# A change to a kernel

A Trainium2 kernel in raw Bass. Each change is traced through the code before it is run; then its result is given, and at the end why.

## The inputs

From the reference program:

~~~python
D_MODEL = 1024
BATCH = 1
SEQ = 256
DEPTH = 1
N_META = 16
CONV_W = D_MODEL // 2
CONV_GROUPS = 8
LRU_W = D_MODEL // 2
LRU_HEADS = 8
D_MIX = CONV_W + LRU_W
D_IN = 2 * CONV_W + 2 * LRU_W
CONV_K = 31
LRU_CONV_K = 4
RG_C = 8.0
N_EXPERTS = 32
TOP_K = 4
D_EXPERT = D_MODEL
SWIGLU_ALPHA = 1.702
SWIGLU_LIMIT = 7.0
NORM_EPS = 1e-6
LN_EPS = 1e-5
kernel_name = "hymba_conformer_rglru_moe_block"
_drawn_inputs = setup_inputs
def setup_inputs(seed: int = 0) -> dict:
    key = jax.random.key(seed)
    ks = jax.random.split(key, 24)
    f32 = jnp.float32
    L = DEPTH
    nrm = lambda k, shape, fan_in: jax.random.normal(k, shape, f32) * (fan_in ** -0.5)
    small = lambda k, shape, s=0.02: jax.random.normal(k, shape, f32) * s
    blk = LRU_W // LRU_HEADS
    u = jax.random.uniform(ks[14], (L, LRU_W), f32, 0.9, 0.999)
    a0 = u ** (1.0 / RG_C)
    lam = jnp.log(a0) - jnp.log1p(-a0)
    return {
        "x": jax.random.normal(ks[0], (BATCH, SEQ, D_MODEL), f32),
        "meta_tokens": jax.random.normal(ks[1], (N_META, D_MODEL), f32),
        "g_mix": 1.0 + small(ks[2], (L, D_MODEL)),
        "w_in": nrm(ks[3], (L, D_MODEL, D_IN), D_MODEL),
        "conv_dw_w": nrm(ks[4], (L, CONV_K, CONV_W), CONV_K),
        "conv_dw_b": small(ks[5], (L, CONV_W)),
        "conv_ln_g": 1.0 + small(ks[6], (L, CONV_W)),
        "conv_ln_b": small(ks[7], (L, CONV_W)),
        "lru_conv_w": nrm(ks[8], (L, LRU_CONV_K, LRU_W), LRU_CONV_K),
        "lru_conv_b": small(ks[9], (L, LRU_W)),
        "lru_wa": nrm(ks[10], (L, LRU_HEADS, blk, blk), blk),
        "lru_ba": small(ks[11], (L, LRU_W)),
        "lru_wx": nrm(ks[12], (L, LRU_HEADS, blk, blk), blk),
        "lru_bx": small(ks[13], (L, LRU_W)),
        "lru_lambda": lam,
        "w_out": nrm(ks[15], (L, D_MIX, D_MODEL), D_MIX),
        "g_ffn": 1.0 + small(ks[16], (L, D_MODEL)),
        "w_router": nrm(ks[17], (L, D_MODEL, N_EXPERTS), D_MODEL),
        "b_router": small(ks[18], (L, N_EXPERTS), 0.01),
        "w_gate_up": nrm(ks[19], (L, N_EXPERTS, D_MODEL, 2 * D_EXPERT), D_MODEL),
        "b_gate_up": small(ks[20], (L, N_EXPERTS, 2 * D_EXPERT)),
        "w_down": nrm(ks[21], (L, N_EXPERTS, D_EXPERT, D_MODEL), D_EXPERT),
        "b_down": small(ks[22], (L, N_EXPERTS, D_MODEL)),
        "g_final": 1.0 + small(ks[23], (D_MODEL,)),
    }
def setup_inputs(seed=0):
    import zlib
    import numpy as np
    out = dict(_drawn_inputs(seed))
    spreads = {}
    factors = {'lru_ba': 14.985, 'lru_bx': 10.75, 'b_gate_up': 5.563, 'b_down': 6.398, 'g_final': 8.45}
    for name, (base, spread) in spreads.items():
        noise = np.random.default_rng([zlib.crc32(name.encode()), seed]).standard_normal(out[name].shape)
        drawn = base * np.exp(spread * noise) if base else spread * noise
        out[name] = __import__('jax').numpy.asarray(drawn.astype(out[name].dtype))
    for name, factor in factors.items():
        out[name] = (out[name] * factor).astype(out[name].dtype)
    return out
~~~

## The kernel

This version passes the check below. Parts that the changes do not touch are left out, as marked.

~~~python
import concourse.bass as bass
from concourse import mybir
from concourse.alu_op_type import AluOpType as ALU
from contextlib import ExitStack
import numpy as np
f32 = mybir.dt.float32
bf16 = mybir.dt.bfloat16
i32 = mybir.dt.int32
ACT = mybir.ActivationFunctionType
AX = mybir.AxisListType
P = 128
D = 1024
KD = D // P
META = 16
SEQ = 256
# ... lines 16 to 18 left out
CC = CW // P
# ... lines 20 to 23 left out
NE = 32
TOPK = 4
F2 = 2 * D
SLOTS = 64
# ... lines 28 to 59 left out
def build(nc, x, meta, g_mix, w_in, cdw, cdb, clg, clb, lcw, lcb, lwa, lba, lwx, lbx, lam,
          w_out, g_ffn, w_router, b_router, w_gu, b_gu, w_dn, b_dn, g_final, const, out):
    ctx = ExitStack()
    with ctx:
        def sb(name, cols, dt=f32):
            return ctx.enter_context(nc.sbuf_tensor(name, [P, cols], dt))
        def sem(name):
            return ctx.enter_context(nc.semaphore(name))
        gu_ring = ctx.enter_context(nc.sbuf_tensor("gu_ring", [P, 2, KD, F2], f32))
        dn_ring = ctx.enter_context(nc.sbuf_tensor("dn_ring", [P, 2, KD, D], f32))
        xh = ctx.enter_context(nc.sbuf_tensor("xh", [P, TT, D], f32))
        reg3 = sb("reg3", KD * T)
        reg4 = sb("reg4", CC * 302 + T)
        bgu = sb("bgu", 512)
# ... lines 74 to 85 left out
        early = dn_ring[:, 0, :, :].rearrange("p k n -> p (k n)")
        xg = early[:, 0:KD * T].rearrange("p (k t) -> p k t", k=KD)
        rb = early[:, KD * T:(KD + 1) * T]
        gate0 = early[:, (KD + 1) * T:(KD + 2) * T]
        o = 4 * D
        uT = early[:, o:o + KD * T].rearrange("p (k t) -> p k t", k=KD)
        sq_scr = early[:, o:o + 2 * D]
        o += KD * T
        yc = early[:, o:o + CC * SEQ].rearrange("p (c t) -> p c t", c=CC)
        o += CC * SEQ
# ... lines 96 to 101 stand in the diff
        metah = gu_ring[0:META, 1, KD - 1, 0:D]
        vrow = gu_ring[0:NV, 1, KD - 2, 0:CW]
        grow = gu_ring[0:NG, 1, KD - 2, CW:CW + P]
        o = 0
        gpad = reg4[:, o:o + CC * 302].rearrange("p (c t) -> p c t", c=CC)
        o += CC * 302
        sig = reg4[:, o:o + T]
        lnsq = gpad[:, :, 0:SEQ]
        mixl = lnsq
        bdiag = xh[:, 0, :].rearrange("p (c n) -> p c n", c=2 * CC)
        dg = yc[:, 0, :].rearrange("p (t n) -> p t n", t=TT)
# ... lines 113 to 130 left out
        last_sigm = gu_ring[:, 1, 4, 0:512]
# ... lines 132 to 140 left out
        selb = small(SLOTS)
# ... lines 142 to 169 left out
        top32 = slice(3 * NE, P)
# ... lines 171 to 184 left out
        outb = gu_ring[:, 1, 2, :].rearrange("p (t d) -> p t d", t=TT)
        sqb = gu_ring[:, 1, 3, :].rearrange("p (t d) -> p t d", t=TT)
        pair = [ctx.enter_context(nc.psum_tensor(f"bank{i}", [P, 1024], f32)) for i in range(2)]
        bank = [pair[i // 2][:, 512 * (i % 2):512 * (i % 2) + 512] for i in range(4)]
        bank += [ctx.enter_context(nc.psum_tensor(f"bank{i}", [P, 512], f32)) for i in range(4, 8)]
        accb = [[bank[0], bank[1]], [bank[2], bank[3]]]
        gub = [bank[4], bank[5]]
# ... lines 192 to 200 left out
            return colv[:, c * NV + v:c * NV + v + 1]
        def gcol(k):
            return colv[:, CC * NV + k:CC * NV + k + 1]
        id_in, x_in, meta_in = sem("id_in"), [sem("x_in0"), sem("x_in1")], sem("meta_in")
        g_in, lam_in, vec_in, cst_in = sem("g_in"), sem("lam_in"), sem("vec_in"), sem("cst_in")
        tri_ok, selb_ok = sem("tri_ok"), sem("selb_ok")
        lruw_in, route_in, bgu_in = sem("lruw_in"), sem("route_in"), sem("bgu_in")
        win_in = [[sem(f"win_in{p}_{b}") for b in range(2)] for p in range(2 + (KD - 2) // 2)]
        wout_in = [sem(f"wout_in{j}") for j in range(4)]
        gu_in = [[sem(f"gu_in{s}_{j}") for j in range(GP)] for s in range(2)]
# ... lines 211 to 216 stand in the diff
        wout_used = sem("wout_used")
        dv = sem("dve_step")
        bd_zero, wr_ok = sem("bd_zero"), sem("wr_ok")
        set_ok, g_ps, g_ok, vecT, vec_ok = sem("set_ok"), sem("g_ps"), sem("g_ok"), sem("vecT"), sem("vec_ok")
        sq0_ok, ms_ok, rt_ok, dg_ok, rb_ps = sem("sq0_ok"), sem("ms_ok"), sem("rt_ok"), sem("dg_ok"), sem("rb_ps")
        xT_ps, xT_dve, xT_act, uT_ok = sem("xT_ps"), sem("xT_dve"), sem("xT_act"), sem("uT_ok")
        zg_ps, z_ps, zg_act, z_dve, zx_act, zr_act = (sem(n) for n in ("zg_ps", "z_ps", "zg_act", "z_dve", "zx_act", "zr_act"))
        tap_act, rx_zero = sem("tap_act"), sem("rx_zero")
        prod_act, sum_pool = sem("prod_act"), sem("sum_pool")
        sp_act, sp_pool = sem("sp_act"), sem("sp_pool")
        lu_ok, lg_ps, lg_act, lr_act, la_act = sem("lu_ok"), sem("lg_ps"), sem("lg_act"), sem("lr_act"), sem("la_act")
        sq_ok, rinv_ok = sem("sq_ok"), sem("rinv_ok")
        yc_ok, mean_ps, xc_ok, sq2_ok, var_ps = (sem(n) for n in ("yc_ok", "mean_ps", "xc_ok", "sq2_ok", "var_ps"))
        lns_ok, yn_ok = sem("lns_ok"), sem("yn_ok")
        mixc_ok, mixl_ok, h_ps, h_ok = sem("mixc_ok"), sem("mixl_ok"), sem("h_ps"), sem("h_ok")
        hsq_ok, lgp_ps, lgT_ok, lgn_ps = sem("hsq_ok"), sem("lgp_ps"), sem("lgT_ok"), sem("lgn_ps")
        rt2_ok, rinv2_ok, back_ps, xn_ok = sem("rt2_ok"), sem("rinv2_ok"), sem("back_ps"), sem("xn_ok")
        ex_in, ex_ok, mask_ok, pos_ps = sem("ex_in"), sem("ex_ok"), sem("mask_ok"), sem("pos_ps")
        x_dve, x_pe, fx_ok, q_ok = sem("x_dve"), sem("x_pe"), sem("fx_ok"), sem("q_ok")
        oh_ok, gath_ps, xg_ok = sem("oh_ok"), sem("gath_ps"), sem("xg_ok")
        xgc_ok, xgT_ps = sem("xgc_ok"), sem("xgT_ps")
        first_ps, first_ok, sqs_ok = sem("first_ps"), sem("first_ok"), sem("sqs_ok")
        glu_ok, gu_read, sg_ok, act_ok = sem("glu_ok"), sem("gu_read"), sem("sg_ok"), sem("act_ok")
        gT_ps, gT_ok, aT_ps, aT_ok = sem("gT_ps"), sem("gT_ok"), sem("aT_ps"), sem("aT_ok")
        y_ps, y_ok = sem("y_ps"), sem("y_ok")
        tail_in, gfin_in, fin_dve, fin_sq, fin_ev, bd_ps, ms3_ok, rt3_ok, inv3_ok, out_ok, out_act, out_done = (
            sem(n) for n in ("tail_in", "gfin_in", "fin_dve", "fin_sq", "fin_ev", "bd_ps", "ms3_ok", "rt3_ok", "inv3_ok",
                             "out_ok", "out_act", "out_done"))
# ... lines 245 to 251 stand in the diff
            return gu_v[e, :, PK * F2 * j:PK * F2 * (j + 1)]
        def gu_half(s, j):
            return gu_ring[:, s, 4 * j:4 * j + 4, :].rearrange("p k n -> p (k n)")
# ... lines 255 to 265 stand in the diff
            first = p - p % 2
            both = gu_ring[:, 0, first:first + 2, :].rearrange("p a f -> p (a f)").rearrange("p (k b n) -> p k b n", k=KD, b=2)
            return both[:, :, :, P * (p % 2):P * (p % 2 + 1)]
        def win_sem(p, b):
            return win_in[p if p < 2 else 1 + p // 2][b]
        vec_rows = [(V_CW, 16, cdw[0, 0:16, :]), (V_CW + 16, TAPS - 16, cdw[0, 16:TAPS, :]), (V_CB, 1, cdb), (V_LG, 1, clg), (V_LB, 1, clb), (V_LW, LTAPS, lcw[0]),
                    (V_LCB, 1, lcb), (V_BA, 1, lba), (V_BX, 1, lbx)]
        block = ctx.enter_context(nc.Block())
        @block.sync
        def _(sp):
            sp.dma_start(cst[:, C_ID:C_ID + P], const[:, C_ID:C_ID + P]).then_inc(id_in, 16)
# ... lines 277 to 282 left out
            def win_pair(p):
                both = gu_ring[:, 0, p:p + 2, :].rearrange("p a f -> p (a f)").rearrange("p (k b n) -> p k b n", k=KD, b=2)
                for b in (1, 0):
                    src = w_in_v[:, :, 2 * (p // CC) + b, p % CC:p % CC + 2, :].rearrange("p k c n -> p k (c n)")
                    sp.dma_start(both[:, :, b, :], src).then_inc(win_sem(p, b), 16)
            win_single(0)
            for r, n, src in vec_rows:
                sp.dma_start(vrow[r:r + n, :], src).then_inc(vec_in, 16)
# ... lines 291 to 299 left out
            for w, src in enumerate((lwa, lwx)):
                s4 = src[0].rearrange("(c h) i j -> h i c j", h=2)
                for h in range(2):
                    sp.dma_start(bdiag[64 * h:64 * h + 64, CC * w:CC * (w + 1), 64 * h:64 * h + 64], s4[h]).then_inc(lruw_in, 16)
            wout_load(1)
            first_load(0)
            sp.dma_start(wr, w_router[0].rearrange("(k p) e -> p k e", p=P)).then_inc(route_in, 16)
            sp.dma_start(brow, b_router[0].partition_broadcast(P)).then_inc(route_in, 16)
            sp.dma_start(gffn[:, :], g_ffn[0].rearrange("(p k) -> p k", p=P)).then_inc(route_in, 16)
            first_load(1)
            sp.dma_start(cst[:, P:], const[:, P:C_COLS]).then_inc(cst_in, 16)
# ... lines 311 to 320 stand in the diff
            first_load(3)
            for b in range(2):
                sp.dma_start(tails[64 + 32 * b:96 + 32 * b, :], b_dn[0, :, 512 * b:512 * b + 512]).then_inc(tail_in, 16)
            sp.dma_start(gfin_rows, g_final.rearrange("(b n) -> b n", b=2)).then_inc(gfin_in, 16)
            def gu_quarters(s, e, free):
                for j in range(GP):
                    sp.wait_ge(gu_used[s], free[j])
                    sp.dma_start(gu_slot(s, j), gu_rows(e, j)).then_inc(gu_in[s][j], 16)
            def gu_single_rows(e):
                for j in range(GP):
                    k = PK * j
                    if j == 0:
                        for b in range(2):
                            sp.wait_ge(row_used, b + 1)
                            sp.dma_start(half_row(gu_ring[:, 1, 0, :], b), half_row(gu_v[e, :, 0:F2], b)).then_inc(row_in[0], 16)
                    else:
                        sp.wait_ge(row_used, j + 2)
                        sp.dma_start(gu_ring[:, 1, k, :], gu_v[e, :, F2 * k:F2 * (k + 1)]).then_inc(row_in[j], 16)
                    sp.wait_ge(gu_used[1], j + 1)
                    sp.dma_start(gu_ring[:, 1, k + 1, :], gu_v[e, :, F2 * (k + 1):F2 * (k + 2)]).then_inc(gu_in[1][j], 16)
            def gu_part(s, e, free, j):
                sp.wait_ge(gu_used[s], free + j)
                sp.dma_start(gu_half(s, j), gu_half_rows(e, j)).then_inc(guh_in[s][j], 16)
            def gu_load(s, e, free):
                for j in range(2):
                    gu_part(s, e, free, j)
            def dn_load(s, e, done):
                sp.wait_ge(dn_used, done + 1)
# ... lines 349 to 354 stand in the diff
            sp.wait_ge(z_ps, 1)
            dn_piece(0, 1, 0, 4, dq_in[0][0])
            def second_load(j):
                sp.dma_start(gu_slot(0, j), gu_rows(1, j)).then_inc(gu_in[0][j], 16)
            sp.wait_ge(z_ps, CC + 2)
            second_load(2)
            sp.wait_ge(z_ps, KD)
            second_load(3)
            dn_piece(0, 1, 4, 6, dq_in[0][2])
            sp.wait_ge(mixl_ok, 2)
            second_load(0)
            sp.wait_ge(wout_used, 2)
            dn_piece(1, 0, 0, 4, dq_in[1][0])
            sp.wait_ge(tri_ok, 2)
# ... lines 369 to 380 left out
            dn_piece(1, 2, 2, 4, dq_in[1][1])
            sp.wait_ge(row_used, GP + 4)
            dn_piece(1, 2, 4, 6, dq_in[1][2])
            sp.wait_ge(y_ps, 1)
            dn_piece(1, 2, 6, 8, dq_in[1][3])
            gu_quarters(0, 3, (1, 2, 3, 4))
            dn_load(0, 3, 1)
            gu_quarters(1, 4, (5, 6, 7, 8))
            dn_load(1, 4, 2)
            gu_load(0, 5, 5)
# ... lines 391 to 399 stand in the diff
            sp.wait_ge(dn_used, NE - 2)
            dn_piece(0, NE - 1, 0, 1, dq_in[0][0])
            dn_piece(0, NE - 1, 1, 2, row_in[1])
            dn_piece(0, NE - 1, 2, 4, dq_in[0][1])
            sp.wait_ge(y_ps, NE - 2)
            dn_piece(0, NE - 1, 4, 6, dq_in[0][2])
            dn_piece(0, NE - 1, 6, 7, dq_in[0][3])
            dn_piece(0, NE - 1, 7, 8, row_in[2])
            sp.wait_ge(q_ok, 1)
            n_x = sp.value_load(qi[0:1, XCOLS:XCOLS + 1], min_val=0, max_val=XCOLS - 1)
            with sp.If(n_x > 0):
                with sp.Fori(0, n_x) as q:
                    e = sp.value_load(qi[0:1, bass.ds(q, 1)], min_val=0, max_val=NE - 1)
                    gu_load(0, e, q * 2 + (NE + 1))
                    dn_load(0, e, q + (NE - 1))
            for i, (t, b) in enumerate(((0, 0), (0, 1), (1, 1))):
                h = slice(512 * b, 512 * b + 512)
# ... lines 417 to 420 left out
        def _(pool):
            G = nc.gpsimd
            done = [0]
            def after(ins):
                done[0] += 1
                ins.then_inc(sp_pool, 1)
                pool.wait_ge(sp_pool, done[0])
            pool.wait_ge(lam_in, 16)
            after(G.tensor_scalar(spt[3], lamc, -1.0, 0.0, ALU.mult, ALU.max))
            after(G.tensor_scalar(spt[2], lamc, 0.0, None, ALU.max))
            after(G.tensor_tensor(spt[0], spt[3], spt[2], ALU.add))
            pool.wait_ge(xT_ps, KD)
            pool.wait_ge(dg_ok, 1)
            G.memset(bdiag[:, :, :], 0.0).then_inc(bd_zero, 1)
# ... lines 435 to 444 left out
            after(G.tensor_tensor(spt[1], spt[1], spt[2], ALU.mult))
            after(G.tensor_tensor(spt[2], spt[1], spt[1], ALU.mult))
            after(G.tensor_scalar(spt[0], spt[2], 1.0 / 17, None, ALU.mult))
            for d in (15, 13, 11, 9, 7, 5, 3):
                after(G.tensor_scalar(spt[0], spt[0], 1.0 / d, None, ALU.add))
                after(G.tensor_tensor(spt[0], spt[0], spt[2], ALU.mult))
            after(G.tensor_scalar(spt[0], spt[0], 2.0, 2.0, ALU.mult, ALU.add))
            after(G.tensor_tensor(spt[0], spt[0], spt[1], ALU.mult))
            after(G.tensor_tensor(spt[0], spt[0], spt[3], ALU.add))
            after(G.tensor_scalar(sp2, spt[0], 2.0, None, ALU.mult))
            assert done[0] == SP_DONE
            pool.wait_ge(vec_ok, 1)
            for b, half in ((V_BA, hba), (V_BX, hbx)):
                ins = G.tensor_scalar(half, colv[:, 0:CC * NV].rearrange("p (c n) -> p c n", c=CC)[:, :, b], 0.5, None, ALU.mult)
            ins.then_inc(vec_ok, 1)
            pool.wait_ge(route_in, 48)
            pool.wait_ge(g_ok, 1)
            for k in range(KD):
# ... lines 463 to 468 stand in the diff
        def _(act):
            act.dma_start(metah, meta).then_inc(meta_in, 16)
            for r, row in enumerate((g_mix, g_ffn)):
                act.dma_start(grow[KD * r:KD * (r + 1), :], row[0].rearrange("(k n) -> k n", k=KD)).then_inc(g_in, 16)
            act.dma_start(lamc, lam[0].rearrange("(c p) -> p c", p=P), allow_slow_non_contiguous=True).then_inc(lam_in, 16)
            act.wait_ge(set_ok, 1)
            nc.scalar.activation(tiny[:, 38:39], one_col, ACT.Sqrt)
            act.wait_ge(meta_in, 16)
            nc.scalar.activation(early[0:META, 3 * D:4 * D], metah, ACT.Square, accum_out=ssq[0:META, 2:3]).then_inc(sq0_ok, 1)
            act.wait_ge(x_in[1], 16)
            nc.scalar.activation(sq_scr[:, D:2 * D], xh[:, 1, :], ACT.Square, accum_out=ssq[:, 1:2]).then_inc(sq0_ok, 1)
# ... lines 480 to 504 left out
            def first_tap(c, k, out):
                src = gpad[:, c, META + k:META + k + SEQ]
                if k:
                    nc.scalar.activation(out, src, ACT.Copy, scale=col(V_CW + k, c)).then_inc(tap_act, 1)
                else:
                    nc.scalar.activation(out, src, ACT.Identity, scale=col(V_CW, c), bias=col(V_CB, c)).then_inc(tap_act, 1)
# ... lines 511 to 580 left out
            nc.scalar.activation(std2, lgn[:, :, NE], ACT.Sqrt, scale=1.0 / D, bias=eps_col).then_inc(rt2_ok, 1)
            act.wait_ge(rinv2_ok, 1)
            for c in (slice(0, 2), slice(2, 4)):
# ... lines 584 to 594 left out
            def expert(n):
                act.wait_ge(glu_ok, n + 1)
                nc.scalar.activation(sigm, xglu, ACT.Sigmoid, scale=1.702).then_inc(sg_ok, 1)
                gather_copy(n + 1)
                act.wait_ge(gT_ps, n + 1)
                nc.scalar.activation(gT, gub[1][:, 0:SEQ], ACT.Copy).then_inc(gT_ok, 1)
                act.wait_ge(aT_ps, n + 1)
                nc.scalar.activation(actT, gub[0][:, :], ACT.Copy).then_inc(aT_ok, 1)
                act.wait_ge(y_ps, n + 1)
                nc.scalar.activation(yv, db[:, :], ACT.Copy).then_inc(y_ok, 1)
            expert(0)
            with act.Fori(1, NE - 2) as n:
                expert(n)
# ... lines 608 to 610 left out
            def gates_copy(n):
                act.wait_ge(gT_ps, n + 1)
                nc.scalar.activation(gT, gub[1][:, 0:SEQ], ACT.Copy).then_inc(gT_ok, 1)
            def act_copy(n):
                act.wait_ge(aT_ps, n + 1)
                nc.scalar.activation(actT, gub[0][:, :], ACT.Copy).then_inc(aT_ok, 1)
# ... lines 617 to 622 left out
            nc.scalar.activation(last_actT, gub[0][:, :], ACT.Copy).then_inc(aT_ok, 1)
            act.wait_ge(y_ps, NE - 1)
# ... lines 625 to 628 left out
            with act.If(n_x > 0):
                gather_copy(NE)
                with act.Fori(0, n_x) as q:
                    expert(q + NE)
# ... lines 633 to 635 left out
            def root(t):
                act.wait_ge(fin_sq, t + 1)
                nc.scalar.activation(rstd3[:, t:t + 1], ssq3[:, t:t + 1], ACT.Sqrt, scale=1.0 / D, bias=eps_col).then_inc(rt3_ok, 1)
# ... lines 639 to 650 left out
        def _(v):
# ... lines 652 to 672 left out
            V.tensor_tensor_reduce(out=sq_scr[:, 0:D], in0=xh[:, 0, :], in1=xh[:, 0, :], scale=1.0, scalar=0.0,
# ... lines 674 to 683 left out
            V.tensor_scalar(rstd, ssq, 1.0 / D, NEG_EPS, ALU.mult, ALU.add).then_inc(ms_ok, 1)
# ... lines 685 to 720 left out
            def taps(c, first, count):
                for k in range(first, first + count):
# ... lines 723 to 816 left out
            def select(n):
                V.tensor_scalar(selb, ones[:, 0:SLOTS], selt[:, bass.ds(n, 1)], None, ALU.mult).then_inc(selb_ok, 1)
# ... lines 819 to 846 left out
            c9 = slice(0, CAND)
# ... lines 848 to 874 left out
            def list_places():
                v.wait_ge(x_pe, 2)
                V.tensor_copy(fx[c9, 1:2], db[c9, 1:2]).then_inc(fx_ok, 1)
                for i in range(3):
                    r = slice(NE * i, NE * i + NE)
# ... lines 880 to 885 left out
            def expert(n, s, freed, between=None, more=True, sigm=sigm):
                if more:
                    one_hot(n + 1)
                for t in range(TT):
                    ins = V.tensor_scalar(wonehot[:, t, :].rearrange("p (h s) -> p h s", h=2), slot_no.unsqueeze(1).to_broadcast([P, 2, SLOTS]), post[:, t, bass.ds(n, 1)], gatet[:, t, bass.ds(n, 1)], ALU.is_equal, ALU.mult)
                ins.then_inc(oh_ok, 1)
                if between:
                    between()
                v.wait_ge(gu_used[s], freed)
                def half(a, b):
                    return a.rearrange("p (k q) -> p k q", k=4)[:, :, 64 * b:64 * b + 64]
                for b in range(2):
                    glu_v = gub[b][:, :].rearrange("p (q k two) -> p two k q", k=4, two=2)
                    ins = V.tensor_scalar(half(xglu, b), glu_v[:, 0], 7.0, None, ALU.min)
                ins.then_inc(glu_ok, 1)
                for b in range(2):
                    glu_v = gub[b][:, :].rearrange("p (q k two) -> p two k q", k=4, two=2)
                    ins = V.tensor_scalar(half(lin, b), glu_v[:, 1], 7.0, -7.0, ALU.min, ALU.max)
                ins.then_inc(gu_read, 1)
                v.wait_ge(gu_read, n + 1)
                v.wait_ge(glu_ok, n + 1)
                V.scalar_tensor_tensor(lin, lin, 1.0, xglu, ALU.add, ALU.mult).then_inc(dv, 1)
                v.wait_ge(dv, n + (base + 1))
                v.wait_ge(sg_ok, n + 1)
                V.tensor_tensor(actv, lin, sigm, ALU.mult).then_inc(act_ok, 1)
                if more:
                    select(n + 1)
                    gathered(n + 1)
# ... lines 914 to 917 left out
            def two_experts(g, **first):
                expert(g * 2, 1, freed_even(g), **first)
                expert(g * 2 + 1, 0, freed_odd(g))
            expert(0, 1, 4, between=over_64)
            expert(1, 0, 4)
# ... lines 923 to 932 left out
            def table_copies():
                v.wait_ge(x_pe, 4)
                for table, src in ((post, db), (gatet, tb)):
                    ins = V.tensor_copy(table[:, :, NE:], src[:, 0:TT * XCOLS].rearrange("p (t q) -> p t q", t=TT))
# ... lines 937 to 941 left out
            expert(LIST * 2, 1, freed_even(LIST), between=list_places)
            expert(LIST * 2 + 1, 0, freed_odd(LIST), between=list_copies)
            expert(LIST * 2 + 2, 1, freed_even(LIST + 1), between=table_copies)
            expert(LIST * 2 + 3, 0, freed_odd(LIST + 1), between=gain_copies)
# ... lines 946 to 948 left out
            expert(NE - 2, 1, freed_even(NE // 2 - 1))
            expert(NE - 1, 0, freed_odd(NE // 2 - 1), more=False, sigm=last_sigm)
            v.wait_ge(y_ps, NE)
# ... lines 952 to 954 left out
            with v.If(n_x > 0):
# ... lines 956 to 958 left out
                with v.Fori(0, n_x) as q:
                    expert(q + NE, 0, q * 2 + freed_odd(NE // 2))
            v.wait_ge(x_dve, 4)
            def gained(t, b):
                h = slice(512 * b, 512 * b + 512)
# ... lines 964 to 967 left out
            def finished(t, b):
                h = slice(512 * b, 512 * b + 512)
# ... lines 970 to 979 left out
        def _(pe):
            mm = nc.tensor.matmul
            def keep_busy(b, n):
                for _ in range(n):
                    mm(b[:, 0:P], ones[:, :], ones[:, :], start=True, stop=True)
# ... lines 985 to 1002 left out
            def spread_rstd():
                pe.wait_ge(dg_ok, 1)
                pe.wait_ge(xT_act, 6)
                mm(bank[3][:, 0:META], ones[0:META, :], dgm, start=True, stop=True)
                for t in range(TT):
                    ins = mm(bank[3][:, META + t * P:META + (t + 1) * P], ones[:, :], dg[:, t, :], start=False, stop=True, skip_group_check=True)
                ins.then_inc(rb_ps, 1)
            def z_half(p, b):
                pe.wait_ge(win_sem(p, b), 16)
                first = b
# ... lines 1013 to 1024 left out
                for k in range(KD):
                    if p == 0 and first:
# ... lines 1027 to 1032 left out
                    if p == 1 and first and k == 0:
                        pe.wait_ge(uT_ok, KD)
                    ins = mm(bank[2 * (p % 2) + b][:, t0:T], w[:, k, b, :], (uT if p else xg)[:, k, t0:], start=(k == 0), stop=(k == KD - 1))
                    if p == 0 and first and k == 4:
                        spread_rstd()
                if first:
# ... lines 1039 to 1041 left out
            def lru_gates(c):
# ... lines 1043 to 1047 left out
                mm(bank[6 - 2 * (c % 2)][:, 0:T], bdiag[:, c, :], lu[:, c, :], start=True, stop=True)
                mm(bank[7 - 2 * (c % 2)][:, 0:T], bdiag[:, CC + c, :], lu[:, c, :], start=True, stop=True).then_inc(lg_ps, 1)
            def out_proj(k, d):
                m = mixl[:, k - CC, :] if k >= CC else yc[:, k, :]
                return mm(hacc(d), dn_ring[:, 1, k, d * P:(d + 1) * P], m, start=(k == 0 and d < 4), stop=(k == KD - 1), skip_group_check=True)
            for p in range(KD):
# ... lines 1054 to 1060 left out
                if p == CC + 2:
                    pe.wait_ge(yc_ok, CC - 1)
                    mm(bank[4][:, 0:SEQ], ones[:, :], lnr, start=True, stop=True).then_inc(mean_ps, 1)
# ... lines 1064 to 1066 left out
                if p == CC + 2:
                    pe.wait_ge(sqs_ok, CC - 1)
                    mm(bank[5][:, 0:SEQ], ones[:, :], lnr, start=True, stop=True).then_inc(var_ps, 1)
# ... lines 1070 to 1087 left out
            def logits(i):
                pe.wait_ge(h_ok, 2 * i + 2)
                for j in range(2):
                    mm(bank[4][64 * j:64 * j + NE, 0:SEQ], wr[:, 2 * i + j, :], hT[:, 2 * i + j, :], start=(i == 0), stop=(i == 3))
                pe.wait_ge(hsq_ok, 2 * i + 2)
                for j in range(2):
                    ins = mm(bank[4][64 * j + NE:64 * j + 2 * NE, 0:SEQ], ones[:, 0:NE], hsq[:, 2 * i + j, :], start=(i == 0), stop=(i == 3))
                ins.then_inc(lgp_ps, 1)
            def turned_back(t, b, chunks=range(4)):
                for j in chunks:
                    d = 4 * b + j
                    ins = mm(accb[t][b][:, j * P:(j + 1) * P], hT[:, d, t * P:(t + 1) * P], ident, start=(j == 0), stop=True,
                             is_transpose=True, skip_group_check=True)
# ... lines 1101 to 1113 left out
            pe.wait_ge(lgT_ok, 1)
            for t in range(TT):
                ins = mm(lgn[:, t, :], lgT[:, t * P:(t + 1) * P], cst[:, C_SEL:C_SEL + NE + 1], start=(t == 0), stop=True, skip_group_check=True)
            ins.then_inc(lgn_ps, 1)
            turned_back(1, 0)
            turned_back(0, 1)
            turned_back(1, 1)
            def places(n, m):
                mm(bank[6][:, 0:n], tri_b[:, :], m[:, 0, 0:n], start=True, stop=True)
                mm(bank[6][:, n:2 * n], ones_b[:, :], m[:, 0, 0:n], start=False, stop=False, skip_group_check=True)
                mm(bank[6][:, n:2 * n], tri_b[:, :], m[:, 1, 0:n], start=False, stop=True, skip_group_check=True).then_inc(pos_ps, 1)
            def bias(n):
                pe.wait_ge(selb_ok, n + 1)
                for b in range(2):
                    for h in range(2):
                        r = slice(32 * (2 * b + h), 32 * (2 * b + h) + NE)
                        mm(gub[b][64 * h:64 * h + 64, :], selb[r, :], bgu[r, :], start=True, stop=False)
            def gather(n, after):
                pe.wait_ge(oh_ok, after)
                for t in range(TT):
                    for h in range(2):
                        ins = mm(tb[64 * h:64 * h + 64, :], onehot[:, t, :], xn[:, t, 512 * h:512 * h + 512],
                                 start=(t == 0), stop=(t == TT - 1))
                ins.then_inc(gath_ps, 1)
            def turn_gathered(n):
                pe.wait_ge(xgc_ok, n)
                for c in range(4):
                    ins = nc.tensor.transpose(tb[:, c * P:(c + 1) * P], xgn[:, c * P:(c + 1) * P], ident)
                ins.then_inc(xgT_ps, 1)
            def first_gather(i, halves=range(2)):
                for h in halves:
                    for t in range(TT):
                        ins = mm(first_part(i)[:, SLOTS * h:SLOTS * (h + 1)], xn[:, t, 512 * h + P * i:512 * h + P * (i + 1)],
                                 onehot[:, t, :], start=(h == 0 and t == 0), stop=True, skip_group_check=True)
                return ins
            def second_part():
                first_gather(1, (1,)).then_inc(first_ps, 1)
            def third_part():
                pe.wait_ge(xn_ok, 8)
                first_gather(2).then_inc(first_ps, 1)
            def fourth_part():
                pe.wait_ge(mask_ok, 2)
                places(NE, mask)
                first_gather(3).then_inc(xgT_ps, 1)
            def counts():
                for b in range(EXTRA):
# ... lines 1160 to 1166 stand in the diff
            bias(0)
            pe.wait_ge(xn_ok, 4)
            pe.wait_ge(oh_ok, 1)
            first_gather(0).then_inc(first_ps, 1)
            first_gather(1, (0,))
            c9 = slice(0, CAND)
            def combine(n, last=False, tiles=range(TT)):
                pe.wait_ge(y_ok, n + 1)
                for t in tiles:
                    for h in range(2):
                        ins = mm(accb[t][h][:, :], gT[64 * h:64 * h + 64, t * P:(t + 1) * P], yv[64 * h:64 * h + 64, :],
                                 start=False, stop=True, skip_group_check=True)
                        if last:
                            ins.then_inc(bd_ps, 1)
            def gate_up(n, s, loads, before, hooks=(), halves=False, freed=4, rows_out=False, rows_in=False):
# ... lines 1182 to 1187 left out
                for j in range(KD):
                    if before is None and j in (0, 2, 4):
                        pe.wait_ge(first_ok, j // 2 + 1)
                    if before is None and j == 6:
                        pe.wait_ge(xg_ok, 1)
                    if halves and j % 4 == 0:
                        pe.wait_ge(guh_in[s][j // 4], loads * 16)
                    if rows_in and j % PK == 0:
                        pe.wait_ge(row_in[j // PK], 16 if j else 32)
                    if not halves and j % PK == (PK - 1 if rows_in else 0):
                        pe.wait_ge(gu_in[s][j // PK], loads * 16)
# ... lines 1199 to 1205 stand in the diff
                    if j % freed == freed - 1:
                        ins.then_inc(gu_used[s], 1)
                    elif rows_out:
                        ins.then_inc(row_used, 1)
                    if j in hooks:
                        hooks[j]()
            def gates_turned(n):
                pe.wait_ge(gu_read, n + 1)
                for t in range(TT):
                    ins = nc.tensor.transpose(gub[1][:, t * P:(t + 1) * P], wonehot[:, t, :], ident)
                ins.then_inc(gT_ps, 1)
            def act_turned(n):
                pe.wait_ge(act_ok, n + 1)
                for c in range(4):
                    ins = nc.tensor.transpose(gub[0][:, c * P:(c + 1) * P], actv[:, c * P:(c + 1) * P], ident)
                ins.then_inc(aT_ps, 1)
            def down(n, s, loaded, first=False, hooks=(), a=actT, out=db):
                pe.wait_ge(aT_ok, n + 1)
                for k in range(KD):
                    if k in loaded:
                        pe.wait_ge(*loaded[k])
                    at = (k % 4) * P + (k // 4) * SLOTS
                    for h in range(2):
                        ins = mm(out[64 * h:64 * h + 64, :], a[:, at:at + SLOTS], dn_ring[:, s, k, 512 * h:512 * h + 512],
                                 start=(k == 0), stop=(k == KD - 1))
                    if k == 3:
                        ins.then_inc(dn_used, 1)
                    if first and k in (0, 1, 5):
                        ins.then_inc(row_used, 1)
                    if k in hooks:
                        hooks[k]()
                ins.then_inc(y_ps, 1)
            def dn_halves(s, loads):
                return {0: (dh_in[s][0], loads * 16), 4: (dh_in[s][1], loads * 16)}
            def expert_up(n, s, loads, before, hooks=(), before_turn=None, before_down=None, tiles=range(TT), **pieces):
                gate_up(n, s, loads, before, hooks, **pieces)
# ... lines 1242 to 1251 left out
            def expert(n, s, loads, before, loaded, down_with=None, **extra):
                expert_up(n, s, loads, before, **extra)
                down(n, s, loaded, **(down_with or {}))
            def list_places():
                pe.wait_ge(x_dve, 1)
                pe.wait_ge(y_ok, LIST * 2)
                mm(db[c9, 1:2], tri_b[c9, 0:CAND], fxb, start=True, stop=True).then_inc(x_pe, 1)
            def wait_list():
                pe.wait_ge(x_dve, 3)
            def add_b_down():
                pe.wait_ge(tail_in, 32)
                for t in range(TT):
                    for b in range(2):
                        r = slice(64 + 32 * b, 96 + 32 * b)
                        mm(accb[t][b][:, :], gateT[r, t * P:(t + 1) * P], tails[r, :],
                           start=False, stop=True, skip_group_check=True)
            def list_counts():
                pe.wait_ge(x_dve, 2)
                pe.wait_ge(y_ok, LIST * 2 + 1)
                for t in range(TT):
                    nc.tensor.transpose(tb[0:NE, t * P:(t + 1) * P], post[:, t, 0:NE], ident)
                    for r in (slice(64, 96), top32):
                        mm(tb[r, SEQ + t * P:SEQ + (t + 1) * P], gatet[:, t, 0:NE], ident, start=True, stop=True)
                mm(db[0:NE, 0:XCOLS], rr[:, 0:NE], sel96, start=True, stop=True)
                mm(db[top32, 0:XCOLS], rr[:, 0:NE], sel96, start=True, stop=True)
                mm(db[:, XCOLS:2 * XCOLS], rr, sel96, start=True, stop=True)
                mm(db[0:1, 2 * XCOLS:3 * XCOLS], cst[c9, C_EID:C_EID + 1], sel96, start=True, stop=True)
                mm(db[0:1, 3 * XCOLS:3 * XCOLS + 1], fx[c9, 0:1], ones[c9, 0:1], start=True, stop=True).then_inc(x_pe, 1)
            def list_tables():
                pe.wait_ge(y_ok, LIST * 2 + 2)
                for t in range(TT):
                    ts = slice(t * XCOLS, (t + 1) * XCOLS)
                    mm(db[:, ts], postT[:, t * P:(t + 1) * P], sel32, start=True, stop=False)
                    mm(db[:, ts], ones[c9, :], thr96, start=False, stop=True)
                    ins = mm(tb[:, ts], gateT[top32, t * P:(t + 1) * P], sel32b, start=True, stop=True)
                ins.then_inc(x_pe, 1)
                add_b_down()
            def wait_tables():
                pe.wait_ge(q_ok, 1)
            def gain_rows():
                pe.wait_ge(gfin_in, 16)
                pe.wait_ge(y_ok, LIST * 2 + 3)
                for b, out in ((0, db), (1, tb)):
                    ins = mm(out[:, :], ident[NE:NE + 2, NE + b:NE + b + 1].to_broadcast([2, P]), gfin_rows, start=True, stop=True)
                ins.then_inc(x_pe, 1)
# ... lines 1297 to 1304 stand in the diff
            expert(1, 0, 1, 0, quarters(0, (1, 0, 1, 1)), freed=PK)
            expert(2, 1, 2, 1, quarters(1, (3, 1, 2, 2)), freed=PK, rows_in=True)
            expert(3, 0, 2, 2, dn_halves(0, 1))
            mid = KD // 2
            expert(4, 1, 3, 3, dn_halves(1, 1), hooks={mid: list_places})
            expert(5, 0, 1, 4, dn_halves(0, 2), halves=True, hooks={mid: list_counts}, before_turn=wait_list)
            two_experts(LIST + 1, dict(hooks={mid: list_tables}, before_turn=wait_tables),
                        dict(hooks={mid: gain_rows}, before_turn=wait_gain))
            with pe.Fori(LIST + 2, NE // 2 - 1) as g:
                two_experts(g)
            def combine_29():
                combine(NE - 3, tiles=(0,))
            def turn_31():
                act_turned(NE - 1)
            def combine_30():
                combine(NE - 2)
                pe.wait_ge(oh_ok, 2 * NE)
# ... lines 1322 to 1328 stand in the diff
            with pe.If(n_x > 0):
                gather(NE, 2 * NE + 1)
# ... lines 1331 to 1337 stand in the diff
def kernel(**inputs):
    import numpy as _np
    import concourse.bacc as _bacc
    from concourse import mybir as _mybir
    from concourse.bass_utils import run_bass_kernel_spmd as _run
    nc = _bacc.Bacc("TRN2", target_bir_lowering=False, num_devices=1, dynamic_dma_scratch_size=1024)
    names = ["x", "meta_tokens", "g_mix", "w_in", "conv_dw_w", "conv_dw_b", "conv_ln_g", "conv_ln_b",
             "lru_conv_w", "lru_conv_b", "lru_wa", "lru_ba", "lru_wx", "lru_bx", "lru_lambda", "w_out",
             "g_ffn", "w_router", "b_router", "w_gate_up", "b_gate_up", "w_down", "b_down", "g_final"]
    arrays, args = {}, []
    for name in names + ["shape_constants"]:
# ... lines 1349 to 1351 left out
    out = nc.dram_tensor("out_0", (1, SEQ, D), _mybir.dt.float32, kind="ExternalOutput").ap()
# ... lines 1353 to 1355 left out
~~~

## The check

Each version is built for the chip and then run in the instruction-level simulator with its race detector on. The run must end, and the outputs must be finite and agree with the reference within bounds. A version can fail by a data race, a semaphore race, a deadlock, NaN or inf, wrong values, a read of memory that it has not written, or a refusal by the build. The simulator fills memory that was never written with NaN and refuses most reads of bytes that still belong to an earlier tile. The race detector takes semaphore waits and drains, with what follows from them, as order. Queue order serves between TensorE's matmuls and transposes, except in the row-tile case below; on another engine it does not order a compute instruction's write after an earlier compute instruction's read, whatever the distance. It also counts as data races, when nothing orders them, two engines on one PSUM bank and 32-partition quadrant, reads included; two matmuls from different row tiles of one tiling mode into one bank and quadrant; and two Pool instructions in which different Q7 cores both read or both write the same 16 partitions, the cores being counted from each operand's start partition. A wait on an engine's compute instruction covers its earlier compute instructions. Most reads of SBUF or PSUM bytes last written under another tensor's name are refused, padding included.

## Change 1, to the kernel above

~~~diff
--- before.py
+++ after.py
@@ -96,6 +96,8 @@
         lnr = early[:, o:o + SEQ]
         o += SEQ
         tri = early[:, o:o + P]
+        o += P
+        bgu_rows = early[:, o:o + 512]
         scr = gu_ring[:, 0, 0:CC, :]
         rx = scr[:, :, 0:275]
         rg, lu, ltau, li, lr = (scr[:, :, 276 + T * i:276 + T * (i + 1)] for i in range(5))
@@ -211,6 +213,7 @@
         guh_in = [[sem(f"guh_in{s}_{j}") for j in range(2)] for s in range(2)]
         dq_in = [[sem(f"dq_in{s}_{j}") for j in range(4)] for s in range(2)]
         dh_in = [[sem(f"dh_in{s}_{j}") for j in range(2)] for s in range(2)]
+        dw_in = [sem("dw_in0"), sem("dw_in1")]
         gu_used = [sem("gu_used0"), sem("gu_used1")]
         row_in, row_used = [sem(f"row_in{j}") for j in range(GP)], sem("row_used")
         dn_used = sem("dn_used")
@@ -245,7 +248,7 @@
         w_in_v = w_in[0].rearrange("(k p) (b c n) -> p k b c n", p=P, b=4, c=CC)
         w_out_v = w_out[0].rearrange("(k p) n -> p k n", p=P)
         gu_v = w_gu[0].rearrange("e (p k) n -> e p (k n)", p=P)
-        dn_v = w_dn[0].rearrange("e (h p k) n -> e h p (k n)", h=2, p=P)
+        dn_v = w_dn[0].rearrange("e (p k) n -> e p (k n)", p=P)
         def gu_slot(s, j):
             return gu_ring[:, s, PK * j:PK * (j + 1), :].rearrange("p k n -> p (k n)")
         def gu_rows(e, j):
@@ -255,11 +258,13 @@
         def gu_half_rows(e, j):
             return gu_v[e, :, 4 * F2 * j:4 * F2 * (j + 1)]
         def half_row(a, b):
-            return a.rearrange("p (h b n) -> p h b n", h=2, b=2)[:, :, b, :]
+            return a[:, 1024 * b:1024 * b + 1024]
+        def of_half(a, h):
+            return a.rearrange("p (q h r) -> p h q r", h=2, r=8)[:, h, :, :]
         def dn_slot(s, a, b):
             return dn_ring[:, s, a:b, :].rearrange("p k n -> p (k n)")
         def dn_rows(e, a, b):
-            return dn_v[e, a // 4, :, D * (a % 4):D * (a % 4 + b - a)]
+            return dn_v[e, :, D * a:D * b]
         def win_at(p):
             if p < 2:
                 return gu_ring[:, 0, p, :].rearrange("p (k b n) -> p k b n", k=KD, b=2)
@@ -311,10 +316,8 @@
             sp.dma_start(tri, const[:, C_TRI:]).then_inc(cst_in, 16)
             wout_load(2)
             first_load(2)
-            for b in range(2):
-                for h in range(2):
-                    r = slice(32 * (2 * b + h), 32 * (2 * b + h) + NE)
-                    sp.dma_start(bgu[r, :], b_gu[0, :, 1024 * h + 512 * b:1024 * h + 512 * b + 512]).then_inc(bgu_in, 16)
+            for i in range(4):
+                sp.dma_start(bgu_rows[32 * i:32 * i + NE, :], b_gu[0, :, 512 * i:512 * i + 512]).then_inc(bgu_in, 16)
             wout_load(3)
             sp.wait_ge(xT_ps, KD)
             sp.wait_ge(vecT, 1)
@@ -349,6 +352,9 @@
                 sp.dma_start(dn_slot(s, 0, 4), dn_rows(e, 0, 4)).then_inc(dh_in[s][0], 16)
                 sp.wait_ge(y_ps, done + 1)
                 sp.dma_start(dn_slot(s, 4, 8), dn_rows(e, 4, 8)).then_inc(dh_in[s][1], 16)
+            def dn_whole(s, e, done):
+                sp.wait_ge(y_ps, done + 1)
+                sp.dma_start(dn_slot(s, 0, KD), dn_rows(e, 0, KD)).then_inc(dw_in[s], 16)
             def dn_piece(s, e, a, b, done):
                 sp.dma_start(dn_slot(s, a, b), dn_rows(e, a, b)).then_inc(done, 16)
             sp.wait_ge(z_dve, 1)
@@ -391,9 +397,9 @@
             dn_load(0, 5, 3)
             with sp.Fori(3, NE // 2 - 1) as g:
                 gu_load(1, g * 2, g * 2 + 3)
-                dn_load(1, g * 2, g * 2 - 2)
+                dn_whole(1, g * 2, g * 2 - 2)
                 gu_load(0, g * 2 + 1, g * 2 + 1)
-                dn_load(0, g * 2 + 1, g * 2 - 1)
+                dn_whole(0, g * 2 + 1, g * 2 - 1)
             gu_quarters(1, NE - 2, (NE + 1, NE + 1, NE + 2, NE + 2))
             gu_quarters(0, NE - 1, (NE - 1, NE - 1, NE, NE))
             dn_load(1, NE - 2, NE - 4)
@@ -463,6 +469,14 @@
                 ins = nc.gpsimd.tensor_scalar(wr[:, k, :], wr[:, k, :], gcol(KD + k), None, ALU.mult)
             ins.then_inc(wr_ok, 1)
             nc.gpsimd.memset(ones_b[:, :], 1.0).then_inc(tri_ok, 1)
+            pool.wait_ge(bgu_in, 64)
+            pool.wait_ge(tri_ok, 1)
+            for b in range(2):
+                for i in range(2):
+                    src = bgu_rows[32 * (2 * b + i):32 * (2 * b + i) + NE, :]
+                    for h in range(2):
+                        r = slice(32 * (2 * b + h), 32 * (2 * b + h) + NE)
+                        after(G.tensor_copy(bgu[r, 256 * i:256 * i + 256].rearrange("p (q r) -> p q r", r=8), of_half(src, h)))
             pool.wait_ge(cst_in, 32)
             nc.gpsimd.tensor_copy(tri_b[:, :], tri).then_inc(tri_ok, 1)
         @block.scalar
@@ -1160,7 +1174,6 @@
                     for t in range(TT):
                         ins = mm(db[b * NE:(b + 1) * NE, 0:1], mask[:, t, :], ones_b[:, 0:1], start=(t == 0), stop=(t == TT - 1))
                 ins.then_inc(x_pe, 1)
-            pe.wait_ge(bgu_in, 64)
             pe.wait_ge(mask_ok, 1)
             pe.wait_ge(tri_ok, 2)
             places(1, mask0)
@@ -1199,7 +1212,7 @@
                     for b in range(2):
                         for h in range(2):
                             ins = mm(gub[b][64 * h:64 * h + 64, :], xgT[:, j, :],
-                                     gu_ring[:, s, j, 1024 * h + 512 * b:1024 * h + 512 * b + 512],
+                                     of_half(gu_ring[:, s, j, 1024 * b:1024 * b + 1024], h),
                                      start=False, stop=(j == KD - 1))
                         if rows_out and j == 0 and b == 0:
                             ins.then_inc(row_used, 1)
@@ -1297,8 +1310,8 @@
             def wait_gain():
                 pe.wait_ge(x_dve, 4)
             def two_experts(g, first=None, then=None):
-                expert(g * 2, 1, g - 2, g * 2 - 1, dn_halves(1, g - 1), halves=True, **(first or {}))
-                expert(g * 2 + 1, 0, g - 1, g * 2, dn_halves(0, g), halves=True, **(then or {}))
+                expert(g * 2, 1, g - 2, g * 2 - 1, {0: (dw_in[1], (g - 2) * 16)}, halves=True, **(first or {}))
+                expert(g * 2 + 1, 0, g - 1, g * 2, {0: (dw_in[0], (g - 2) * 16)}, halves=True, **(then or {}))
             def quarters(s, counts):
                 return {2 * j: (dq_in[s][j], n * 16) for j, n in enumerate(counts) if n}
             expert(0, 1, 1, None, quarters(1, (1, 0, 1, 1)), freed=PK, rows_out=True, down_with=dict(first=True), hooks={0: second_part, 2: third_part, 4: fourth_part, 6: counts})
@@ -1322,7 +1335,7 @@
                 gates_turned(NE - 1)
             expert_up(NE - 2, 1, 4, NE - 3, hooks={5: combine_29}, tiles=(1,))
             gate_up(NE - 1, 0, 3, NE - 2)
-            down(NE - 2, 1, dn_halves(1, NE // 2 - 2), hooks={5: turn_31})
+            down(NE - 2, 1, dn_halves(1, 2), hooks={5: turn_31})
             down(NE - 1, 0, {0: (dq_in[0][0], 32), 1: (row_in[1], 32), 2: (dq_in[0][1], 16), 4: (dq_in[0][2], 32), 6: (dq_in[0][3], 32), 7: (row_in[2], 32)},
                  hooks={1: combine_30}, a=last_actT, out=tb)
             n_x = pe.value_load(qi[0:1, XCOLS:XCOLS + 1], min_val=0, max_val=XCOLS - 1)
@@ -1331,7 +1344,7 @@
                 turn_gathered(NE)
                 with pe.Fori(0, n_x) as q:
                     expert_up(q + NE, 0, q + (NE // 2 - 2), q + (NE - 1), halves=True)
-                    down(q + NE, 0, dn_halves(0, q + (NE // 2 - 1)))
+                    down(q + NE, 0, dn_halves(0, q + 3))
                     pe.wait_ge(y_ok, q + (NE + 1))
             pe.wait_ge(gT_ok, NE)
             combine(NE - 1, last=True)
~~~

### Trace

1. The hunks, in order.
- `bgu_rows`: new 512-column alias of `early` (`dn_ring` slot 0), after `tri`.
- New semaphores `dw_in[0..1]`.
- `dn_v`: partition p, row k is now `w_down` row 8p+k; `dn_rows` is a plain slice.
- `half_row` becomes a contiguous 1024 columns; new `of_half` view.
- SP: four bias DMAs go to `bgu_rows`, still on `bgu_in`.
- `dn_whole` replaces `dn_load` in the SP loop.
- Pool: eight `tensor_copy` from `bgu_rows` to `bgu`, each through `after` (`sp_pool`).
- PE: `pe.wait_ge(bgu_in, 64)` removed; the moving operand uses `of_half`; new counts on `dw_in` and `dh_in`.

2. Where does `bgu_rows` lie? `gpad` has 302 = 30 + T columns, so T = 272. The offsets are 4096 + 2176 (`uT`) + 1024 (`yc`) + 256 (`lnr`) = 7552 for `tri`, and 7680 for `bgu_rows`, ending at 8192 = KD·D. It fits exactly, in row 7, with no overlap. The four DMAs write all 128 partitions and 512 columns under the name `dn_ring`, and `pool.wait_ge(bgu_in, 64)` precedes the first read.

3. Can expert 1's down weights overwrite row 7 early? The printed early loads are `dn_piece(0, 1, 0, 4, ...)` and `dn_piece(0, 1, 4, 6, ...)`, rows 0 to 5. Expert 1 waits on `dq_in[0][3]` for rows 6 to 8. That load is not among the printed lines ahead of `sp.wait_ge(tri_ok, 2)`, so it comes after that wait. `tri_ok` reaches 2 on the `tri_b` copy, issued after the last `after` wait, so all eight copies are complete by then.

4. Is `bgu` ready for `bias(0)` without the removed wait? `pe.wait_ge(tri_ok, 2)` stands before it, and step 3's chain covers the Pool writes. The two increments of `tri_ok` are separated by `pool.wait_ge(tri_ok, 1)`. `bias` is the only printed reader of `bgu`. Pool's wait on `bgu_in` depends only on SP reaching those DMAs. The assert on `SP_DONE` runs before the new `after` calls, and later increments only pass that value.

5. Do the Pool copies race across Q7 cores? The Trainium skill, "GPSIMD Engine Reference", states that consecutive Pool instructions are no barrier between cores, and that a wait on the producer's semaphore is needed.
- b=0, i=0: the source is partitions 0-31. h=0 writes `bgu[0:32, 0:256]`, h=1 writes `bgu[32:64, 0:256]`.
- b=0, i=1: the source is 32-63, written to the same two partition ranges, columns 256:512.
- b=1 repeats this on partitions 64-127.

Every copy has 32 partitions and starts at a multiple of 32. Counted from each operand's start, cores 0-1 serve both operands. Earlier Pool instructions on 128 partitions (the `colv` reads, `wr`, `ones_b`) put cores 2-7 on partitions 32-127, which would clash with cores 0-1 at those partitions. `pool.wait_ge(tri_ok, 1)` waits on the memset, which covers the earlier instructions. Each copy then waits for itself, so the final 128-partition `tri_b` copy is ordered as well. All operands are fp32 in SBUF. The Trainium skill does not say that a Pool copy must keep its start partition.

6. Does the gate/up permutation match the down layout? For bank b, half h, the PSUM column n = 8q + r (q < 64) holds weight column 1024b + 16q + 8h + r.
- The Vector view `(q k two)` gives r = 2k + two, so the feature is f = 512b + 8q + 4h + k, with gate and linear interleaved.
- `half(xglu, b)` places it at column 128k + 64b + q of partitions 64h + slot.
- Transposing chunk c = k gives partition p = 64b + q and column 128k + 64h + slot, so f = 8p + 4h + k.
- `down` uses `at = (k % 4) * P + (k // 4) * SLOTS`, so step K has h = K//4, k = K%4 and f = 8p + K.

The new `dn_v` holds row 8p + K at `dn_ring[p, s, K]`. For example p=65, K=6 gives b=1, q=1, h=1, k=2, f = 512+8+4+2 = 526 = 8·65+6. The two agree.

7. The bias. `bgu[32(2b+h)+e, n]` must equal `b_gu[e, 1024b + 16(n//8) + 8h + n%8]`. With n = 256i + 8q + r, that is column 512(2b+i) + 16q + 8h + r. Row block 2b+i of `bgu_rows` holds columns from 512(2b+i), and `of_half` picks 16q + 8h + r with q < 32. Both shapes are [32, 32, 8].

8. The moving operand is [128, 64, 8] with steps 16 and 1, 512 elements, all inside the partition's row. The output stays 512 fp32 columns, one bank. `half_row`: the b=0 matmuls of row 0 now read columns 0:1024, both h, and `row_used` is incremented after the h=1 matmul. The Trainium skill, "PSUM — Partial Sum Buffer", states that matmuls complete in program order, so the release covers exactly the columns that `half_row(.., 0)` overwrites.

9. `dw_in` counts. SP runs g = 3..14. PE calls `two_experts(LIST + 1)`; `list_places` in expert 4 waits `y_ok >= LIST * 2`, so LIST = 2 and g = 3, and the loop then runs 4..14. The waits are (g−2)·16: 16 at g=3, 96 at g=8, 192 at g=14, one DMA per trip on each semaphore.

Write after read: `dn_whole(1, 6, 4)` waits `y_ps >= 5`, the end of `down(4)`, the slot's last user. `dn_whole(0, 7, 5)` waits 6, the end of `down(5)`. At g=14 the waits are 27 and 28. The next increment of `dw_in[1]` is issued after `y_ps >= 7`, which PE raises after its wait for 16, so no later DMA can meet an earlier wait. `dn_used` is still incremented in every `down`, so `NE - 2` keeps its meaning.

Deadlock: SP now blocks on `y_ps` only, which the old `dn_load` also waited on at the same value.

10. `dh_in` counts. Slot 1 gets loads for expert 4 (16) and expert 30 (32), matching `dn_halves(1, 2)`. Slot 0 gets expert 3 (16), expert 5 (32) and extras q+3. `dn_load(1, 30, 28)` waits `dn_used >= 29`, which is k=3 of `down(28)`, and `y_ps >= 29`. Those lines are unchanged and still free rows 0-3 and rows 4-7. `last_sigm` and `last_actT` keep the same column layout, with the lines at 617-622 left out.

11. Weighing. The permutation, the bias order and all counts close. The riskiest new accesses are the Pool copies that read `bgu_rows` and shift partitions, closed by `pool.wait_ge(tri_ok, 1)`, the `after` waits and `sp.wait_ge(tri_ok, 2)`. The residual risk is a refusal of the shifted Pool copy or the strided moving operand. The forecast is a pass.

Verdict before the run: it passes the check (chance of passing: 80 in 100).

### Result

The version passed the check. It also gave the right result on a Trainium2 chip.

## Why change 1 passed

A near version failed with a data race:

~~~text
PsumBankConflict: PSUM bank conflict (core 0): PE WRITE(bank4) and the earlier PE WRITE(bank4) both use PSUM bank 4, partitions 0-31, and nothing orders them: the earlier instruction is PE instruction #281 and engine PE is only synchronized with PE instructions through #265. PSUM collision: two Tensor Engine matmuls from different row tiles (stationary operands at SBUF partitions 0 and 32, tiling mode 32x64) write the same PSUM bank quadrant (partitions 0-63 and 0-63) without ordering. The PE array runs different row tiles of one tiling mode concurrently; on trn2 this is NRT error 1004 (PSUM_COLLISION) at 4 or more fp32 columns per matmul and silently wrong sums at 1-2 columns.
[cut]
~~~

From that version to this one (the hunks that bear on the fault; 2 others are left out):

~~~diff
--- before.py
+++ after.py
@@ -468,4 +470,12 @@
             ins.then_inc(wr_ok, 1)
             nc.gpsimd.memset(ones_b[:, :], 1.0).then_inc(tri_ok, 1)
+            pool.wait_ge(bgu_in, 64)
+            pool.wait_ge(tri_ok, 1)
+            for b in range(2):
+                for i in range(2):
+                    src = bgu_rows[32 * (2 * b + i):32 * (2 * b + i) + NE, :]
+                    for h in range(2):
+                        r = slice(32 * (2 * b + h), 32 * (2 * b + h) + NE)
+                        after(G.tensor_copy(bgu[r, 256 * i:256 * i + 256].rearrange("p (q r) -> p q r", r=8), of_half(src, h)))
             pool.wait_ge(cst_in, 32)
             nc.gpsimd.tensor_copy(tri_b[:, :], tri).then_inc(tri_ok, 1)
@@ -1130,9 +1140,7 @@
                 pe.wait_ge(selb_ok, n + 1)
                 for b in range(2):
-                    for i in range(2):
-                        r = slice(32 * (2 * b + i), 32 * (2 * b + i) + NE)
-                        for h in range(2):
-                            mm(gub[b][64 * h:64 * h + 64, 256 * i:256 * i + 256], selb[r, :], of_half(bgu[r, :], h),
-                               start=(i == 0), stop=False, skip_group_check=True)
+                    for h in range(2):
+                        r = slice(32 * (2 * b + h), 32 * (2 * b + h) + NE)
+                        mm(gub[b][64 * h:64 * h + 64, :], selb[r, :], bgu[r, :], start=True, stop=False)
             def gather(n, after):
                 pe.wait_ge(oh_ok, after)
@@ -1167,5 +1175,4 @@
                         ins = mm(db[b * NE:(b + 1) * NE, 0:1], mask[:, t, :], ones_b[:, 0:1], start=(t == 0), stop=(t == TT - 1))
                 ins.then_inc(x_pe, 1)
-            pe.wait_ge(bgu_in, 64)
             pe.wait_ge(mask_ok, 1)
             pe.wait_ge(tri_ok, 2)
~~~

The interleaved gate/up layout needs the bias permuted too, and that is the fragile place. The near version permuted it inside `bias`: for one `b` and `h`, both `i` wrote `gub[b][64 * h:64 * h + 64, 256 * i:256 * i + 256]` with `selb[r, :]` starting at partition `32 * (2 * b + i)`. For b=0, h=0 that is row tiles at SBUF partitions 0 and 32 writing partitions 0-63 of `gub[0]`, which is `bank[4]`: the pair the message describes. The message and the Trainium skill, "PSUM — Partial Sum Buffer", give the same rule: matmuls from different row tiles of one tiling mode may not write one bank and quadrant unordered, even at disjoint columns, and PE queue order does not separate them.

This version moves the permutation to eight Pool copies from `bgu_rows` and keeps `mm(gub[b][64 * h:64 * h + 64, :], selb[r, :], bgu[r, :], start=True, stop=False)` with `r` from `2 * b + h`. Each row tile then owns one bank and one 64-partition half, so no two share a quadrant. The copies are ordered by `pool.wait_ge(bgu_in, 64)`, `pool.wait_ge(tri_ok, 1)` and `after`; `pe.wait_ge(tri_ok, 2)` precedes `bias(0)`, since the `tri_b` copy follows the last `after` wait.

The trace in hindsight. Steps 4 and 5, the Pool ordering and `pe.wait_ge(tri_ok, 2)`, with the index recounts of steps 6 and 7, decided the forecast. The trace never tested why the unchanged `bias` matmuls are safe across row tiles, the hazard the near version hit. Step 3 rested on left-out lines for expert 1's load of rows 6 and 7; step 9 inferred LIST = 2 and step 2 T = 272; step 10 named its left-out lines. The result settles both doubts of step 11: the partition-shifted Pool copy and the strided moving operand built, passed, and gave the right result on the chip.

To carry over. When a change permutes columns of a matmul's operands, list for each matmul with a stationary operand of at most 64 partitions its start partition, bank and output quadrants, and check that no two row tiles of one tiling mode share a bank and quadrant without a wait or an explicit drain. Where a helper engine does the permutation instead, trace the wait chain from its last copy to the first matmul that reads it.
